# A change to a kernel

A Trainium2 kernel in Tile. Each change is traced through the code before it is run; then its result is given, and at the end why.

## The inputs

From the reference program:

~~~python
D_MODEL = 1024
BATCH = 1
SEQ = 512
DEPTH = 2
CHUNK = 64
D_RWKV = D_MODEL // 2
RWKV_HEAD = 64
RWKV_HEADS = D_RWKV // RWKV_HEAD
LORA_W = 64
LORA_A = 64
LORA_V = 32
LORA_G = 160
RWKV_GN_EPS = 64e-5
D_MLSTM = D_MODEL // 2
MLSTM_HEADS = 4
MLSTM_HEAD = D_MLSTM // MLSTM_HEADS
CONV_W = 4
MLSTM_NORM_EPS = 1e-5
D_FF = ((8 * D_MODEL // 3 + 255) // 256) * 256
NORM_EPS = 1e-6
HALF = 0.5
RW_SPLITS = (D_RWKV, D_RWKV, D_RWKV, LORA_W, LORA_A, LORA_G)
ML_SPLITS = (D_MLSTM, D_MLSTM, D_MLSTM, D_MLSTM, MLSTM_HEADS, MLSTM_HEADS)
N_RW_IN = 3 * D_RWKV + LORA_W + LORA_A + LORA_G
N_ML_IN = 4 * D_MLSTM + 2 * MLSTM_HEADS
N_GATE = 2 * D_MODEL
N_IN = N_RW_IN + N_ML_IN + N_GATE
kernel_name = "hybrid_rwkv7_mlstm_macaron"
~~~

The reference program's inputs, by name, type and shape:

~~~text
x: float32 [1, 512, 1024]
ffn1_norm: float32 [2, 1024]
ffn1_w_in: float32 [2, 1024, 5632]
ffn1_w_out: float32 [2, 2816, 1024]
mix_norm: float32 [2, 1024]
w_in: float32 [2, 1024, 5928]
shift_mu: float32 [2, 1824]
rw_w0: float32 [2, 512]
rw_w_up: float32 [2, 64, 512]
rw_a0: float32 [2, 512]
rw_a_up: float32 [2, 64, 512]
rw_g_up: float32 [2, 160, 512]
rw_k_k: float32 [2, 512]
rw_k_a: float32 [2, 512]
rw_r_k: float32 [2, 8, 64]
rw_gn_w: float32 [2, 512]
rw_gn_b: float32 [2, 512]
vres_down: float32 [1, 1024, 32]
vres_up: float32 [1, 32, 512]
vres_bias: float32 [1, 512]
ml_conv_w: float32 [2, 4, 1024]
ml_conv_b: float32 [2, 1024]
ml_i_bias: float32 [2, 4]
ml_f_bias: float32 [2, 4]
ml_norm_w: float32 [2, 512]
br_a: float32 [2, 512, 1024]
br_b: float32 [2, 512, 1024]
w_out: float32 [2, 1024, 1024]
ffn2_norm: float32 [2, 1024]
ffn2_w_in: float32 [2, 1024, 5632]
ffn2_w_out: float32 [2, 2816, 1024]
final_norm: float32 [1024]
~~~

## The kernel

This version passes the check below. Parts that the changes do not touch are left out, as marked.

~~~python
import math
from contextlib import ExitStack
import numpy as np
import concourse.bacc as bacc
import concourse.bass as bass
import concourse.tile as tile
from concourse import mybir
from concourse.bass_utils import run_bass_kernel_spmd
F32 = mybir.dt.float32
F32R = mybir.dt.float32r
AF = mybir.ActivationFunctionType
ALU = mybir.AluOpType
PSUM = bass.MemoryType.PSUM
DRAM = bass.MemoryType.DRAM
P = 128
D = 1024
T = 512
L = 2
FF = 2816
KD = D // P
KF = FF // P
NH = 8
CH = 64
NC = T // CH
EXPM05 = math.exp(-0.5)
RMS_EPS = 1e-6
GN_EPS = 64e-5
LN_EPS = 1e-5
ML0 = 1824
G0 = 3880
WIN_TILES = (
# ... lines 32 to 40 left out
def _swap(start):
    out = []
    for i in range(4):
        out += list(range(start + 128 * i + 64, start + 128 * i + 128))
        out += list(range(start + 128 * i, start + 128 * i + 64))
    return out
def _win_columns():
    tiles = {}
# ... lines 49 to 66 left out
_COLS = {}
def _col(name, n):
    _COLS[name] = (_COLS["_n"], n)
    _COLS["_n"] += n
# ... lines 71 to 78 left out
NCOL = _COLS.pop("_n")
def _layout(inp):
    inp = {k: np.ascontiguousarray(v) for k, v in inp.items()}
# ... lines 82 to 84 left out
    def blocks(w):
        k, n = w.shape
        return w.reshape(k // P, P, n // P, P).transpose(2, 1, 0, 3)
# ... lines 88 to 106 left out
    sw = np.array(_swap(0))
# ... lines 108 to 110 left out
    vec = np.zeros((L, P, NCOL), f)
    def put(l, name, v):
        s, n = _COLS[name]
        vec[l, :, s : s + n] = np.asarray(v).reshape(n, P).T
    for l in range(L):
# ... lines 116 to 134 left out
        if l > 0:
            put(l, "vb", inp["vres_bias"][l - 1][sw])
        put(l, "cw", inp["ml_conv_w"][l])
        put(l, "cb", inp["ml_conv_b"][l])
        put(l, "nw", inp["ml_norm_w"][l])
        b = np.zeros(P, f)
        b[32:36] = inp["ml_i_bias"][l]
        b[64:68] = inp["ml_f_bias"][l]
        put(l, "ifb", b)
    out["vec"] = vec
    out["fin"] = np.ascontiguousarray(inp["final_norm"].reshape(KD, P).T)
    mats = np.zeros((L, P, 3, 512), f)
    for l in range(L):
        mats[l, 0:64, 0] = inp["rw_w_up"][l]
        mats[l, 64:128, 0] = inp["rw_a_up"][l]
        mats[l, :, 1] = inp["rw_g_up"][l][0:128][:, sw]
        mats[l, 0:32, 2] = inp["rw_g_up"][l][128:160][:, sw]
        if l > 0:
            mats[l, 96:128, 2] = inp["vres_up"][l - 1][:, sw]
    out["mats"] = mats
    r = np.arange(P)
    half = r // 64
    cst = np.zeros((P, 8, P), f)
    cst[:, 0] = np.eye(P)
    cst[:, 1] = 1.0 / D
    cst[:, 2] = (half[:, None] == half[None, :]).astype(f)
    cst[:, 3] = (half[:, None] != half[None, :]).astype(f)
    cst[:, 4] = cst[:, 2] / 64.0
    s = (r % 64)[:, None]
    t = np.arange(64)[None, :]
    sign = np.where(half == 0, -1.0, 1.0)[:, None]
    cst[:, 5, 0:64] = (s < t) * sign
    cst[:, 5, 64:128] = s <= t
    cst[:, 6, 0:64] = s == t
    out["cst"] = cst
    big = np.zeros((P, 2, 512), f)
    big[:, 0] = (np.arange(512) % CH != 0).astype(f)[None]
    for h in range(4):
        big[32 + h, 1, 128 * h : 128 * h + 128] = 1.0
    out["big"] = big
    out["tid"] = np.tile(np.eye(32, dtype=f).reshape(32, 4, 8).transpose(1, 0, 2), (32, 1, 1))
    return out
_SHAPES = {
    "xt": (P, KD, T),
    "f1i": (L, KF, 2, P, KD * P), "f1o": (L, KD, P, KF * P),
    "f2i": (L, KF, 2, P, KD * P), "f2o": (L, KD, P, KF * P),
    "wi": (L, len(WIN_TILES), P, KD * P), "br": (L, KD, P, KD * P), "wo": (L, KD, P, KD * P),
    "vec": (L, P, NCOL), "fin": (P, KD), "mats": (L, P, 3, 512),
    "cst": (P, 8, P), "big": (P, 2, 512), "tid": (P, 32, 8),
}
ORDER = "P0 R0 G0 X0 P1 I0 M0 X1 O0 P2 I1 G1 X2 H0 M1 O1 P3 I2 G2 X3 H1 M2 O2 I3 G3 H2 M3 O3 H3"
POOL_EVERY = 1000000
AHEAD = 0
class Scope:
    def __init__(self, tc, side=None):
        self.tc, self.held, self.side = tc, [], side
    def tile(self, shape, dtype, name):
        t = self.tc.tile(list(shape), dtype, name=name, side=self.side)
        self.held.append(t)
        return t.tile
    def close(self):
        for t in reversed(self.held):
            t.free()
        self.held = []
class Trunk:
    def __init__(self, ctx, tc, a, out, dbg=None):
        self.tc, self.nc, self.a, self.out, self.dbg = tc, tc.nc, a, out, dbg or {}
        pool = lambda n, b, **k: ctx.enter_context(tc.tile_pool(name=n, bufs=b, **k))
        self.pw = pool("weights", 3)
        self.nw, self.mixing = 0, False
        self.pt = pool("tmp", 2)
        self.pmm = pool("mm", 3, space=PSUM)
        self.pmx = pool("mx", 5, space=PSUM)
        self.pd = pool("dram", 1, space=DRAM)
        self.keep = Scope(tc)
        nc = self.nc
        k = self.keep.tile
        self.xh = k((P, KD, T), F32R, "xh")
        self.xl = k((P, KD, T), F32R, "xl")
        self.rstd = k((P, T), F32, "rstd")
        self.acc = k((P, T), F32, "acc")
        self.cst = k((P, 8, P), F32, "cst")
        self.big = k((P, 2, 512), F32, "big")
        self.fin = k((P, KD), F32, "fin")
        self.tid = k((P, 32, 8), F32, "tid")
        self.vec = [k((P, NCOL), F32, f"vec{l}") for l in range(L)]
        self.k256 = [k((P, 4), F32, f"k256_{l}") for l in range(L)]
        self.eps = k((P, 4), F32, "eps")
        self.onemu = [k((P, 15), F32, f"onemu{l}") for l in range(L)]
        self.residual()
        for i, e in enumerate((RMS_EPS, GN_EPS, LN_EPS)):
            nc.gpsimd.memset(self.eps[:, i : i + 1], e)
        nc.scalar.copy(out=self.eps[:, 3:4], in_=self.eps[:, 0:1])
        nc.sync.dma_start(out=self.vec[0], in_=a["vec"][0])
        first = self.weights(a["f1i"][0, 0, 0], cuts=(0, 2, 4, 6, 8), between=lambda c: [
            nc.sync.dma_start(out=self.h[:, i, :], in_=a["xt"][:, i, :]) for i in ((0,), (1, 2), (3, 4), (5, 6))[c]])
# ... lines 231 to 234 left out
        dram = lambda n, k, s: [self.pd.tile(s, F32, name=f"{n}{i}", tag=f"{n}{i}") for i in range(k)]
# ... lines 236 to 243 left out
    def constants(self):
        nc, a = self.nc, self.a
        nc.sync.dma_start(out=self.vec[1], in_=a["vec"][1])
        nc.sync.dma_start(out=self.big, in_=a["big"])
        nc.sync.dma_start(out=self.fin, in_=a["fin"])
        nc.sync.dma_start(out=self.tid, in_=a["tid"])
        for l in range(L):
            nc.gpsimd.tensor_scalar(out=self.k256[l], in0=self.cols(l, "k_k"), scalar1=256.0, scalar2=None, op0=ALU.mult)
            s0 = _COLS["mu_misc"][0]
            nc.gpsimd.tensor_scalar(out=self.onemu[l], in0=self.vec[l][:, s0 : s0 + 15], scalar1=-1.0, scalar2=1.0, op0=ALU.mult, op1=ALU.add)
    def residual(self):
        self.hs = Scope(self.tc, "right")
        self.h = self.hs.tile((P, KD, T), F32, "h")
    def cols(self, l, name):
        s, n = _COLS[name]
        return self.vec[l][:, s : s + n]
    def col(self, l, name, i=0):
        s, n = _COLS[name]
        return self.vec[l][:, s + i : s + i + 1]
    def dump(self, name, ap):
        if name in self.dbg:
            d = self.dbg[name]
            self.nc.sync.dma_start(out=d if len(ap.shape) == 2 else d.rearrange("p (c t) -> p c t", c=NC), in_=ap)
    def mm(self, name="mm"):
        return self.pmm.tile([P, 512], F32, name=name, tag="mm")
    def mx(self, name="mx"):
        return self.pmx.tile([P, 512], F32, name=name, tag="mx")
    def tmp(self, name, bufs=2):
        return self.pt.tile([P, 512], F32, name=name, tag=name, bufs=bufs)
    def weights(self, src, nk=KD, cuts=None, between=lambda c: None):
        nc = self.nc
        raw = self.pw.tile([P, KD * P], F32, name="wraw", tag="wraw", bufs=2)
        hi = self.pw.tile([P, KD * P], F32R, name="whi", tag="whi", bufs=2)
        lo = self.pw.tile([P, KD * P], F32R, name="wlo", tag="wlo", bufs=2)
# ... lines 278 to 288 left out
    def product(self, ps, w, k, xh, xl, first, last):
        nc = self.nc
        hi, lo = (t[:, k * P : k * P + P] for t in w)
        nc.tensor.matmul(ps, lhsT=hi, rhs=xh, start=first, stop=False)
        nc.tensor.matmul(ps, lhsT=hi, rhs=xl, start=False, stop=False)
        nc.tensor.matmul(ps, lhsT=lo, rhs=xh, start=False, stop=last)
    def project(self, src, xh=None, xl=None):
        xh, xl = (self.xh, self.xl) if xh is None else (xh, xl)
        w = self.early.pop() if self.early else self.weights(src)
        ps = self.mm()
        for k in range(KD):
            self.product(ps, w, k, xh[:, k, :], xl[:, k, :], k == 0, k == KD - 1)
        return ps
    def split(self, hi, lo, x):
        nc = self.nc
        nc.scalar.copy(out=hi, in_=x)
        nc.vector.tensor_tensor(out=lo, in0=x, in1=hi.bitcast(F32), op=ALU.subtract)
    def feed(self, i, gain):
        nc = self.nc
        h = self.h[:, i, :]
        if gain is not None:
            nc.scalar.activation(out=self.xh[:, i, :], in_=h, func=AF.Copy, scale=gain)
            nc.vector.scalar_tensor_tensor(
                out=self.xl[:, i, :], in0=h, scalar=gain, in1=self.xh[:, i, :].bitcast(F32), op0=ALU.mult, op1=ALU.subtract
            )
    def squares(self, i):
        nc, h = self.nc, self.h[:, i, :]
        if i == 0:
            nc.scalar.activation(out=self.acc, in_=h, func=AF.Square)
        else:
            sq = self.tmp("sq", 1)
            nc.scalar.activation(out=sq, in_=h, func=AF.Square)
            eng = nc.vector if i == KD - 1 else nc.gpsimd
            eng.tensor_tensor(out=self.acc, in0=self.acc, in1=sq, op=ALU.add)
    def rsqrt(self, out, in_, eps, scale=1.0):
        nc = self.nc
        nc.scalar.activation(out=out, in_=in_, func=AF.Ln, bias=eps, scale=scale)
        nc.scalar.activation(out=out, in_=out, func=AF.Exp, scale=-0.5)
    def norm(self):
        nc = self.nc
        ps = self.mx()
        nc.tensor.matmul(ps, lhsT=self.cst[:, 1, :], rhs=self.acc, start=True, stop=True)
        self.rsqrt(self.rstd, ps, self.eps[:, 0:1])
    def ffn(self, l, m, done, first=None):
        nc = self.nc
        win, wout = self.a[f"f{m}i"], self.a[f"f{m}o"]
        sc = Scope(self.tc)
        hh = [sc.tile((P, T), F32R, f"hh{j}") for j in range(KF)]
        hl = [sc.tile((P, T), F32R, f"hl{j}") for j in range(KF)]
# ... lines 338 to 365 left out
    def shifted(self, ps, name, i, out):
        nc = self.nc
        mu = self.col(self.l, name, i)
        s0 = _COLS[name][0] - _COLS["mu_misc"][0] + i
        om = self.onemu[self.l][:, s0 : s0 + 1]
        z = self.zt[self.zi % 2]
        self.zi += 1
        nc.vector.tensor_tensor(out=z[:, 3 : T + 3], in0=ps, in1=self.rstd, op=ALU.mult)
        zp, zc = z[:, 2 : T + 2], z[:, 3 : T + 3]
        if len(out.shape) == 3:
            zp, zc = (x.rearrange("p (c t) -> p c t", c=NC) for x in (zp, zc))
        nc.scalar.activation(out=out, in_=zp, func=AF.Copy, scale=mu)
        nc.vector.scalar_tensor_tensor(out=out, in0=zc, scalar=om, in1=out, op0=ALU.mult, op1=ALU.add)
    def mixers(self, l, done):
        nc = self.nc
        self.l = l
        self.src = {n: self.a["wi"][l, i] for i, n in enumerate(WIN_TILES)}
        src = self.src
        top = Scope(self.tc)
        mats = self.mats = top.tile((P, 3, 512), F32, "mats")
        nc.scalar.dma_start(out=mats, in_=self.a["mats"][l])
        self.zt = [top.tile((P, T + 3), F32, f"zt{i}") for i in range(2)]
        self.zi = 0
        for z in self.zt:
            nc.gpsimd.memset(z[:, 0:3], 0.0)
        zm = self.zm = top.tile((P, T), F32, "zm")
        work = Scope(self.tc)
        self.rwkv_tiles(work)
        self.mlstm_tiles(work)
        ps = self.project(src["misc"])
        self.norm()
        self.shifted(ps, "mu_misc", 0, zm)
        self.rwkv_common()
        steps = {
# ... lines 400 to 409 left out
        gates = [[mg.tile((P, T), F32, f"g{n}{i}") for n in "ab"] for i in range(8)]
        uh = mg.tile((P, KD, T), F32R, "uh")
        ul = mg.tile((P, KD, T), F32R, "ul")
        my = Scope(self.tc)
        yh = [my.tile((P, T), F32R, f"yh{i}") for i in range(8)]
        yl = [my.tile((P, T), F32R, f"yl{i}") for i in range(8)]
# ... lines 416 to 449 left out
    def gate_spilled(self, i):
        nc = self.nc
        for j, n in enumerate("ab"):
            g = self.tmp(f"t{1 + j}", 1)
            nc.vector.tensor_tensor(out=g, in0=self.project(self.src[f"g{n}{i}"]), in1=self.rstd, op=ALU.mult)
            nc.scalar.activation(out=g, in_=g, func=AF.Sigmoid)
            nc.sync.dma_start(out=self.gd[2 * i + j], in_=g)
    def transposes(self, ps, blocks):
        for j, b in enumerate(blocks):
            self.nc.tensor.matmul(ps[:, P * j : P * j + P], lhsT=b, rhs=self.ident, start=True, stop=True, is_transpose=True)
    def mlstm_tiles(self, sc):
        t = lambda s, n: sc.tile(s, F32, n)
        self.m_rc = t((P, T), "rc")
        self.m_gem = t((P, 4, 8), "gem")
        self.m_qk = t((P, 2, T), "qk")
        self.m_v1 = t((P, 4, P + 1), "v1")
        self.m_so = t((P, T), "so")
        self.m_pt = [t((P, T - P * i), f"pt{i}") for i in range(4)]
        self.m_ee = [t((P, T), f"ee{i}") for i in range(2)]
        self.m_hn = t((P, 4, P), "hn")
        self.m_sm = t((P, 4, 16), "sm")
        self.nc.gpsimd.memset(self.m_v1[:, :, P : P + 1], 1.0)
    def mlstm_gates(self):
        nc, l, zm = self.nc, self.l, self.zm
        rc, gem = self.m_rc, self.m_gem
        slab, rt, ru = self.tmp("t1", 1), self.tmp("t0"), self.tmp("t0")
        ifb = self.col(l, "ifb")
        F = slice(64, 68)
        I = slice(32, 36)
        nc.gpsimd.memset(slab, 0.0)
        nc.vector.tensor_scalar(out=rt[F], in0=zm[F], scalar1=ifb[F], scalar2=None, op0=ALU.add)
        nc.scalar.activation(out=ru[F], in_=rt[F], func=AF.Abs)
        nc.scalar.activation(out=ru[F], in_=ru[F], func=AF.Exp, scale=-1.0)
        nc.scalar.activation(out=ru[F], in_=ru[F], func=AF.Ln, bias=1.0)
        nc.vector.tensor_scalar(out=rt[F], in0=rt[F], scalar1=-1.0, scalar2=0.0, op0=ALU.mult, op1=ALU.max)
        nc.vector.tensor_tensor(out=rt[F], in0=rt[F], in1=ru[F], op=ALU.add)
        nc.vector.tensor_tensor_scan(out=ru[F], data0=rt[F], data1=rt[F], initial=0.0, op0=ALU.add, op1=ALU.bypass)
        nc.vector.tensor_copy(out=rt[I], in_=ru[F])
        nc.vector.scalar_tensor_tensor(out=slab[I], in0=zm[I], scalar=ifb[I], in1=rt[I], op0=ALU.add, op1=ALU.add)
        nc.vector.tensor_tensor_scan(out=rc[I], data0=slab[I], data1=slab[I], initial=0.0, op0=ALU.max, op1=ALU.bypass)
        nc.vector.tensor_tensor(out=rt[I], in0=rt[I], in1=rc[I], op=ALU.subtract)
        nc.scalar.activation(out=slab[F], in_=rt[I], func=AF.Exp)
        ps = self.mx()
        self.transposes(ps, [slab[:, P * j : P * j + P] for j in range(4)])
        psv = ps.rearrange("p (j c) -> p j c", j=4)
        nc.vector.tensor_copy(out=gem[:, :, 0:4], in_=psv[:, :, 32:36])
        nc.vector.tensor_copy(out=gem[:, :, 4:8], in_=psv[:, :, 64:68])
    def mlstm_in(self, h):
        nc, l, src = self.nc, self.l, self.src
        for j, n in enumerate("qk"):
            i = 4 * j + h
            z = self.zt[self.zi % 2]
# ... lines 502 to 512 left out
        self.transposes(pv, [z[:, P * j : P * j + P] for j in range(4)])
        nc.scalar.copy(out=self.m_v1[:, :, 0:P], in_=pv.rearrange("p (j c) -> p j c", j=4))
        so = self.m_so
        nc.vector.tensor_tensor(out=so, in0=self.project(src[f"mo{h}"]), in1=self.rstd, op=ALU.mult)
        nc.scalar.activation(out=so, in_=so, func=AF.Sigmoid)
    def mlstm_head(self, h):
        nc, l = self.nc, self.l
        qk, v1, gem, pt = self.m_qk, self.m_v1, self.m_gem, self.m_pt
        I = slice(32, 36)
        pc = self.mx()
        nc.tensor.matmul(pc, lhsT=self.big[I, 1, P * h : P * h + P], rhs=self.m_rc[I], start=True, stop=True)
        for i in range(4):
            n = T - P * i
            e = self.m_ee[i % 2]
            nc.vector.tensor_scalar(out=e[:, :n], in0=pc[:, P * i :], scalar1=gem[:, i, h : h + 1], scalar2=0.0,
                                    op0=ALU.subtract, op1=ALU.max)
            nc.scalar.activation(out=e[:, :n], in_=e[:, :n], func=AF.Exp, scale=-1.0)
            ps = self.mx()
            nc.tensor.matmul(ps[:, :n], lhsT=qk[:, 1, P * i : P * i + P], rhs=qk[:, 0, P * i :], start=True, stop=True)
            p = pt[i]
            nc.vector.scalar_tensor_tensor(out=p, in0=ps[:, :n], scalar=P ** -0.5, in1=e[:, :n], op0=ALU.mult, op1=ALU.mult)
            nc.gpsimd.affine_select(out=p[:, 0:P], in_=p[:, 0:P], pattern=[[1, P]], compare_op=ALU.is_ge,
                                    fill=0.0, base=0, channel_multiplier=-1)
        s, hv = self.m_sm, self.m_hn
        pn = [self.mx(), self.mx()]
        for j in range(4):
            o = pn[j // 2][:, 129 * (j % 2) : 129 * (j % 2) + 129]
            for i in range(j + 1):
                nc.tensor.matmul(o, lhsT=pt[i][:, P * (j - i) : P * (j - i) + P], rhs=v1[:, i, :], start=i == 0, stop=i == j)
        for b in range(2):
            v = pn[b][:, 0:258].rearrange("p (j c) -> p j c", j=2)
            nc.scalar.activation(out=s[:, 2 * b : 2 * b + 2, 0:1], in_=v[:, :, P : P + 1], func=AF.Abs)
        nc.vector.tensor_tensor(out=s[:, :, 0:1], in0=s[:, :, 0:1], in1=gem[:, :, 4 + h : 5 + h], op=ALU.max)
        nc.vector.reciprocal(out=s[:, :, 1:2], in_=s[:, :, 0:1])
        for j in range(4):
# ... lines 548 to 561 left out
    def rwkv_tiles(self, sc):
        t = lambda s, n: sc.tile(s, F32, n)
# ... lines 564 to 573 left out
        for i in range(2):
# ... lines 575 to 577 left out
            s3 = t((P, 16, P), f"s3{i}")
            dc = t((P, NC), f"dc{i}")
            self.r_set.append((avr, mn, rbx, s3, dc))
            for hh in range(2):
                wc = CH * hh
                self.nc.gpsimd.memset(s3[64:128, 8 * hh : 8 * hh + 8, wc : wc + CH], 0.0)
        self.r_gt = t((P, NC, CH), "gt")
        self.r_st = t((P, NC, CH), "st")
        self.r_gn = t((P, T), "gn")
    def rwkv_common(self):
        nc, l, src, wa, sg, zm = self.nc, self.l, self.src, self.r_wa, self.r_sg, self.zm
        self.shifted(self.project(src["wa"]), "mu_wa", 0, wa)
        nc.scalar.activation(out=wa[0:64], in_=wa[0:64], func=AF.Tanh)
        self.shifted(self.project(src["xg"]), "mu_xg", 0, sg)
        nc.scalar.activation(out=sg, in_=sg, func=AF.Sigmoid)
        nc.scalar.activation(out=zm[0:32], in_=zm[0:32], func=AF.Sigmoid)
    def rwkv_in(self, p):
        nc, l, src, mats, wa, zm = self.nc, self.l, self.src, self.mats, self.r_wa, self.zm
        k, a, w, dd, kk, bk = self.r_k, self.r_a, self.r_w, self.r_d, self.r_kk, self.r_bk
        avr, mn, rbx, s3, dc = self.r_set[p % 2]
        chunks = lambda x: x.rearrange("p (c t) -> p c t", c=NC)
        F = slice(P * p, P * p + P)
        a3, v, r = avr[:, :, 0, :], avr[:, :, 1, :], avr[:, :, 2, :]
        d3, k3, w3 = chunks(dd), chunks(kk), chunks(w)
        ps = self.mx()
        nc.tensor.matmul(ps, lhsT=mats[0:64, 0, F], rhs=wa[0:64], start=True, stop=True)
        nc.scalar.activation(out=w, in_=ps, func=AF.Sigmoid, bias=self.col(l, "w0", p))
        ps = self.mx()
        nc.tensor.matmul(ps, lhsT=mats[64:128, 0, F], rhs=wa[64:128], start=True, stop=True)
        nc.scalar.activation(out=a, in_=ps, func=AF.Sigmoid, bias=self.col(l, "a0", p))
        if l > 0:
            ps = self.mx()
            nc.tensor.matmul(ps, lhsT=mats[96:128, 2, F], rhs=zm[96:128], start=True, stop=True)
            vg = self.tmp("ld1", 1)
            nc.scalar.activation(out=vg, in_=ps, func=AF.Sigmoid, bias=self.col(l, "vb", p))
            vf = self.tmp("ld0", 1)
            nc.sync.dma_start(out=vf, in_=self.vfirst[p])
        nc.vector.tensor_tensor_scan(out=w, data0=self.big[:, 0, :], data1=w, initial=0.0, op0=ALU.mult, op1=ALU.add)
        nc.scalar.activation(out=dd, in_=w, func=AF.Exp, scale=-EXPM05)
        nc.scalar.activation(out=w, in_=w, func=AF.Exp, scale=EXPM05)
        nc.gpsimd.tensor_copy(out=dc, in_=d3[:, :, CH - 1])
        nc.vector.tensor_tensor(out=bk[:, :, 0, :], in0=chunks(a), in1=w3, op=ALU.mult)
        nc.vector.tensor_scalar(out=a, in0=a, scalar1=-1.0, scalar2=self.col(l, "k_a", p), op0=ALU.add, op1=ALU.mult)
        self.shifted(self.project(src[f"k{p}"]), "mu_k", p, k)
        nc.scalar.activation(out=kk, in_=k, func=AF.Square, scale=self.col(l, "k_k", p))
        rz = self.project(src[f"r{p}"])
        ps = self.mx()
        nc.tensor.matmul(ps, lhsT=self.cst[:, 2, :], rhs=kk, start=True, stop=True)
        nc.vector.tensor_scalar(out=kk, in0=ps, scalar1=1e-24, scalar2=None, op0=ALU.max)
        nc.scalar.activation(out=kk, in_=kk, func=AF.Ln, scale=65536.0)
        nc.scalar.activation(out=kk, in_=kk, func=AF.Exp, scale=-0.5)
        self.shifted(rz, "mu_r", p, r)
        nc.vector.scalar_tensor_tensor(out=kk, in0=k, scalar=self.k256[l][:, p : p + 1], in1=kk, op0=ALU.mult, op1=ALU.mult)
        nc.vector.tensor_tensor(out=a3[:, :, 1:CH], in0=k3[:, :, 1:CH], in1=d3[:, :, 0 : CH - 1], op=ALU.mult)
        nc.gpsimd.tensor_copy(out=a3[:, :, 0:1], in_=k3[:, :, 0:1])
        nc.vector.tensor_tensor(out=bk[:, :, 0, :], in0=bk[:, :, 0, :], in1=k3, op=ALU.mult)
        nc.vector.scalar_tensor_tensor(out=k, in0=a, scalar=1.0, in1=k, op0=ALU.add, op1=ALU.mult)
        nc.vector.tensor_tensor(out=bk[:, :, 1, :], in0=chunks(k), in1=w3, op=ALU.mult)
        nc.vector.scalar_tensor_tensor(out=chunks(a), in0=r, scalar=self.col(l, "r_k", p), in1=chunks(k), op0=ALU.mult, op1=ALU.mult)
        nc.vector.tensor_tensor(out=r, in0=r, in1=d3, op=ALU.mult)
        self.shifted(self.project(src[f"v{p}"]), "mu_v", p, v)
        if l == 0:
            nc.sync.dma_start(out=chunks(self.vfirst[p]), in_=v)
        else:
            nc.vector.tensor_tensor(out=chunks(vf), in0=chunks(vf), in1=v, op=ALU.subtract)
            nc.vector.tensor_tensor(out=vf, in0=vf, in1=vg, op=ALU.mult)
            nc.vector.tensor_tensor(out=v, in0=v, in1=chunks(vf), op=ALU.add)
    def rwkv_chunks(self, p):
        nc, l, k, a, kk, bk = self.nc, self.l, self.r_k, self.r_a, self.r_kk, self.r_bk
        avr, mn, rbx, s3, dc = self.r_set[p % 2]
        chunks = lambda x: x.rearrange("p (c t) -> p c t", c=NC)
        v, k3 = avr[:, :, 1, :], chunks(kk)
        for q in range(2):
            for hh in range(2):
                R = slice(64 * hh, 64 * hh + 64)
                ps = self.mx()
                ps4 = ps.rearrange("s (c t) -> s c t", c=4)
                for ci in range(4):
                    c = 4 * q + ci
                    nc.tensor.matmul(ps4[:, ci, :], lhsT=bk[R, c, :, :], rhs=avr[R, c, 0:3:2, :], start=True, stop=True)
                n0 = hh * 8 + 4 * q
                m = lambda i: self.cst[:, 5:6, CH * i : CH * i + CH].broadcast_to([P, 4, CH])
                nc.vector.tensor_tensor(out=mn[:, n0 : n0 + 4, :], in0=ps4[:, :, 0:CH], in1=m(0), op=ALU.mult)
                nc.vector.tensor_tensor(out=rbx[:, n0 : n0 + 4, 0:CH], in0=ps4[:, :, CH:], in1=m(1), op=ALU.mult)
        for half in range(2):
            S = slice(32 * half, 32 * half + 32)
            nc.sync.dma_start(out=self.mxd[p][16 * half : 16 * half + 16].rearrange("c s t -> s c t"), in_=mn[S, :, S])
        for q in range(2):
            Q = slice(4 * q, 4 * q + 4)
            ps = self.mx()
            self.transposes(ps, [bk[:, c, :, :] for c in range(4 * q, 4 * q + 4)])
            ps4 = ps.rearrange("s (c f) -> s c f", c=4)
            for hh in range(2):
                nc.scalar.copy(out=rbx[:, 8 * hh + 4 * q : 8 * hh + 4 * q + 4, CH:], in_=ps4[:, :, CH * hh : CH * hh + CH])
            ps = self.mx()
            self.transposes(ps, [avr[:, c, 0:2, :] for c in range(4 * q, 4 * q + 4)])
            ps4 = ps.rearrange("s (c f) -> s c f", c=4)
            for hh in range(2):
                wc, yc = CH * hh, CH - CH * hh
                C = slice(8 * hh + 4 * q, 8 * hh + 4 * q + 4)
                nc.scalar.copy(out=s3[0:64, C, wc : wc + CH], in_=ps4[0:64, :, wc : wc + CH])
                nc.scalar.copy(out=s3[64:128, C, yc : yc + CH], in_=ps4[64:128, :, yc : yc + CH])
        ps = self.mx()
        nc.tensor.matmul(ps, lhsT=self.cst[:, 3, :], rhs=a, start=True, stop=True)
        nc.vector.tensor_tensor(out=k3, in0=chunks(ps), in1=v, op=ALU.mult)
        nc.sync.dma_start(out=self.bonus[p], in_=kk)
    def rwkv_inverse(self, p):
        nc = self.nc
        avr, mn, rbx, s3, dc = self.r_set[p % 2]
        mx, ti, tz, pr, t1p = self.r_mx, self.r_ti, self.r_tz, self.r_pr, self.r_t1p
        for g in range(4):
            nc.sync.dma_start(out=mx[g::4], in_=self.mxd[p])
        nc.gpsimd.memset(mx.rearrange("m j i -> m (j i)")[:, 0::33], 1.0)
        nc.gpsimd.tensor_copy(out=ti, in_=self.tid)
        for i in range(1, 32):
            nc.vector.tensor_tensor(out=pr[:, :, 0 : i + 1], in0=ti[:, 0 : i + 1, :].rearrange("m j c -> m c j"),
                                    in1=mx[:, 0 : i + 1, i].unsqueeze(1).broadcast_to([P, 8, i + 1]), op=ALU.mult)
            nc.vector.tensor_reduce(out=ti[:, i, :], in_=pr[:, :, 0 : i + 1], axis=mybir.AxisListType.X, op=ALU.add)
        nc.vector.tensor_copy(out=tz, in_=ti.rearrange("m j c -> m c j"))
        td, zd = self.td[p], self.zd[p]
        nc.sync.dma_start(out=td, in_=ti[0:64])
        nc.sync.dma_start(out=zd, in_=tz)
        nc.sync.dma_start(out=t1p[0:32].rearrange("j n (g c) -> j n g c", g=4), in_=td.rearrange("(n g) j c -> j n g c", g=4))
        for half in range(2):
            S = slice(32 * half, 32 * half + 32)
            nc.sync.dma_start(out=mn[S, :, S], in_=zd[64 * half : 64 * half + 64].rearrange("(n g) c j -> (g c) n j", g=4))
        ps = self.mx()
        for n in range(16):
            nc.tensor.matmul(ps[32:64, 32 * n : 32 * n + 32], lhsT=mn[0:32, n, 32:64], rhs=t1p[0:32, n, :], start=True, stop=True)
        nc.vector.tensor_copy(out=t1p[32:64], in_=ps[32:64].rearrange("s (n c) -> s n c", n=16))
        ps = self.mx()
        for n in range(16):
            nc.tensor.matmul(ps[0:32, 32 * n : 32 * n + 32], lhsT=t1p[32:64, n, :], rhs=mn[32:64, n, 32:64], start=True, stop=True)
        nc.vector.tensor_copy(out=mn[0:32, :, 32:64], in_=ps[0:32].rearrange("s (n c) -> s n c", n=16))
    def rwkv_out(self, p):
        nc, l, mats, zm, sg = self.nc, self.l, self.mats, self.zm, self.r_sg
        avr, mn, rbx, s3, dc = self.r_set[p % 2]
        gt, st, gn = self.r_gt, self.r_st, self.r_gn
        chunks = lambda x: x.rearrange("p (c t) -> p c t", c=NC)
        y, r = avr[:, :, 0, :], avr[:, :, 2, :]
        for hh in range(2):
            R = slice(64 * hh, 64 * hh + 64)
            O = slice(64 - 64 * hh, 128 - 64 * hh)
            yc = CH - CH * hh
            b0 = 8 * hh
            ps = self.mx()
            for c in range(NC):
                nc.tensor.matmul(ps[0:64, CH * c : CH * c + CH], lhsT=mn[64:128, b0 + c, :], rhs=s3[64:128, b0 + c, yc : yc + CH],
                                 start=True, stop=True)
            nc.scalar.copy(out=s3[0:64, b0 : b0 + 8, yc : yc + CH], in_=chunks(ps[0:64]))
            for q in range(2):
                ps = self.mx()
                ps4 = ps.rearrange("s (c t) -> s c t", c=4)
                for ci in range(4):
                    c = b0 + 4 * q + ci
                    nc.tensor.matmul(ps4[0:64, ci, :], lhsT=mn[0:64, c, :], rhs=s3[0:64, c, :], start=True, stop=True)
                nc.scalar.mul(out=s3[0:64, b0 + 4 * q : b0 + 4 * q + 4, :], in_=ps4[0:64], mul=-1.0)
            for q in range(2):
                ps = self.mx()
                ps4 = ps.rearrange("s (c t) -> s c t", c=4)
                for ci in range(4):
                    c = b0 + 4 * q + ci
                    nc.tensor.matmul(ps4[:, ci, :], lhsT=s3[:, c, :], rhs=rbx[:, c, :], start=True, stop=True)
                Q = slice(4 * q, 4 * q + 4)
                nc.vector.tensor_tensor(out=gt[R, Q, :], in0=ps4[R, :, CH:], in1=self.cst[R, 6:7, 0:CH].broadcast_to([64, 4, CH]), op=ALU.add)
                nc.vector.tensor_tensor(out=r[R, Q], in0=ps4[R, :, 0:CH], in1=r[R, Q], op=ALU.add)
                nc.scalar.copy(out=y[O, Q], in_=ps4[O, :, 0:CH])
        for c in range(NC - 1):
            ps = self.mx()
            for hh in range(2):
                R = slice(64 * hh, 64 * hh + 64)
                yc = CH - CH * hh
                nc.tensor.matmul(ps[R, 0:CH], lhsT=rbx[:, 8 * hh + c, CH:], rhs=s3[:, 8 * hh + c, yc : yc + CH], start=True, stop=c == 0)
                if c > 0:
                    nc.tensor.matmul(ps[R, 0:CH], lhsT=gt[R, c, :], rhs=st[R, c, :], start=False, stop=True)
            nc.vector.tensor_scalar(out=st[:, c + 1, :], in0=ps[:, 0:CH], scalar1=dc[:, c : c + 1], scalar2=None, op0=ALU.mult)
        ps = self.mx()
        for c in range(1, NC):
            for hh in range(2):
                R = slice(64 * hh, 64 * hh + 64)
                O = slice(64 - 64 * hh, 128 - 64 * hh)
                nc.tensor.matmul(ps[O, CH * c : CH * c + CH], lhsT=st[R, c, :], rhs=r[R, c], start=True, stop=True)
        nc.vector.tensor_tensor(out=y[:, 1:], in0=chunks(ps)[:, 1:], in1=y[:, 1:], op=ALU.add)
        self.dump(f"y{l}_{p}", y)
        b = self.tmp("ld0", 1)
        nc.sync.dma_start(out=b, in_=self.bonus[p])
        ps = self.mx()
        nc.tensor.matmul(ps, lhsT=self.cst[:, 4, :], rhs=y, start=True, stop=True)
        nc.vector.tensor_tensor(out=y, in0=y, in1=chunks(ps), op=ALU.subtract)
        nc.scalar.activation(out=chunks(gn), in_=y, func=AF.Square)
        ps = self.mx()
        nc.tensor.matmul(ps, lhsT=self.cst[:, 4, :], rhs=gn, start=True, stop=True)
        self.rsqrt(gn, ps, self.eps[:, 1:2])
        nc.vector.tensor_tensor(out=y, in0=y, in1=chunks(gn), op=ALU.mult)
        nc.vector.tensor_scalar(out=y, in0=y, scalar1=self.col(l, "gn_w", p), scalar2=self.col(l, "gn_b", p), op0=ALU.mult, op1=ALU.add)
        nc.gpsimd.tensor_tensor(out=y, in0=y, in1=chunks(b), op=ALU.add)
        ps = self.mx()
        F = slice(P * p, P * p + P)
        nc.tensor.matmul(ps, lhsT=mats[:, 1, F], rhs=sg, start=True, stop=False)
        nc.tensor.matmul(ps, lhsT=mats[0:32, 2, F], rhs=zm[0:32], start=False, stop=True)
        nc.vector.tensor_tensor(out=y, in0=chunks(ps), in1=y, op=ALU.mult)
        self.dump(f"ya{l}_{p}", y)
        nc.sync.dma_start(out=chunks(self.yd[p]), in_=y)
    def run(self):
        nc = self.nc
        for i in range(KD):
            self.feed(i, self.col(0, "g1", i))
        def begin():
            for i in range(KD):
                sq = self.acc if i == 0 else self.tmp("sq", 1)
                nc.gpsimd.tensor_tensor(out=sq, in0=self.h[:, i, :], in1=self.h[:, i, :], op=ALU.mult)
                if i > 0:
                    nc.gpsimd.tensor_tensor(out=self.acc, in0=self.acc, in1=sq, op=ALU.add)
            self.constants()
        def spill(i, l):
            self.feed(i, self.col(l, "gm", i))
            self.squares(i)
            nc.sync.dma_start(out=self.hd[i], in_=self.h[:, i, :])
        def ready(i, l, name):
            self.feed(i, self.col(l, name, i))
            self.squares(i)
        def scaled(i):
            self.squares(i)
            nc.gpsimd.tensor_scalar(out=self.h[:, i, :], in0=self.h[:, i, :], scalar1=self.fin[:, i : i + 1], scalar2=None, op0=ALU.mult)
# ... lines 802 to 814 left out
def kernel(**inputs):
    arrays = _layout(inputs)
    nc = bacc.Bacc("TRN2", target_bir_lowering=False, num_devices=1)
    a = {n: nc.dram_tensor(n, s, F32, kind="ExternalInput").ap() for n, s in _SHAPES.items()}
    out = nc.dram_tensor("out_0_dram", (D, T), F32, kind="ExternalOutput").ap()
    with tile.TileContext(nc) as tc, ExitStack() as ctx:
        Trunk(ctx, tc, a, out).run()
    r = run_bass_kernel_spmd(nc, [arrays], core_ids=[0])
    return np.ascontiguousarray(r.results[0]["out_0_dram"].T)[None]
~~~

## The check

Each version is built for the chip and then run in the instruction-level simulator with its race detector on. The run must end, and the outputs must be finite and agree with the reference within bounds. A version can fail by a data race, a semaphore race, a deadlock, NaN or inf, wrong values, a read of memory that it has not written, or a refusal by the build. The simulator fills memory that was never written with NaN and refuses most reads of bytes that still belong to an earlier tile. Tile gives a tile its slot at its first write; tiles of one tag take their slots in the order in which the code first writes them, while other ready work may be reordered; a deadlock over slots is found when the kernel is built. The race detector takes semaphore waits and drains, with what follows from them, as order. Queue order serves between TensorE's matmuls and transposes, except in the row-tile case below; on another engine it does not order a compute instruction's write after an earlier compute instruction's read, whatever the distance. It also counts as data races, when nothing orders them, two engines on one PSUM bank and 32-partition quadrant, reads included; two matmuls from different row tiles of one tiling mode into one bank and quadrant; and two Pool instructions in which different Q7 cores both read or both write the same 16 partitions, the cores being counted from each operand's start partition. A wait on an engine's compute instruction covers its earlier compute instructions. Most reads of SBUF or PSUM bytes last written under another tensor's name are refused, padding included.

## Change 1, to the kernel above

~~~diff
--- before.py
+++ after.py
@@ -143,35 +143,37 @@
         put(l, "ifb", b)
     out["vec"] = vec
     out["fin"] = np.ascontiguousarray(inp["final_norm"].reshape(KD, P).T)
-    mats = np.zeros((L, P, 3, 512), f)
+    mats = np.zeros((L, P, 4, 512), f)
     for l in range(L):
         mats[l, 0:64, 0] = inp["rw_w_up"][l]
         mats[l, 64:128, 0] = inp["rw_a_up"][l]
         mats[l, :, 1] = inp["rw_g_up"][l][0:128][:, sw]
-        mats[l, 0:32, 2] = inp["rw_g_up"][l][128:160][:, sw]
+        for q in range(3):
+            mats[l, 32 * q : 32 * q + 32, 2] = inp["rw_g_up"][l][128:160][:, sw]
         if l > 0:
-            mats[l, 96:128, 2] = inp["vres_up"][l - 1][:, sw]
+            for q in range(3):
+                mats[l, 32 * q : 32 * q + 32, 3] = inp["vres_up"][l - 1][:, sw]
     out["mats"] = mats
     r = np.arange(P)
     half = r // 64
-    cst = np.zeros((P, 8, P), f)
-    cst[:, 0] = np.eye(P)
-    cst[:, 1] = 1.0 / D
-    cst[:, 2] = (half[:, None] == half[None, :]).astype(f)
-    cst[:, 3] = (half[:, None] != half[None, :]).astype(f)
-    cst[:, 4] = cst[:, 2] / 64.0
     s = (r % 64)[:, None]
     t = np.arange(64)[None, :]
     sign = np.where(half == 0, -1.0, 1.0)[:, None]
-    cst[:, 5, 0:64] = (s < t) * sign
-    cst[:, 5, 64:128] = s <= t
-    cst[:, 6, 0:64] = s == t
+    cst = np.zeros((P, 4, P), f)
+    cst[:, 0] = np.eye(P)
+    cst[:, 1] = 1.0 / D
+    cst[:, 2, 0:64] = (s < t) * sign
+    cst[:, 2, 64:128] = s <= t
+    cst[:, 3, 0:64] = s == t
     out["cst"] = cst
-    big = np.zeros((P, 2, 512), f)
-    big[:, 0] = (np.arange(512) % CH != 0).astype(f)[None]
+    sel = np.zeros((P, 7, P), f)
+    sel[:, 0] = (half[:, None] == half[None, :]).astype(f)
+    sel[:, 1] = (half[:, None] != half[None, :]).astype(f)
+    sel[:, 2] = sel[:, 0] / 64.0
     for h in range(4):
-        big[32 + h, 1, 128 * h : 128 * h + 128] = 1.0
-    out["big"] = big
+        sel[32 + h, 3 + h] = sel[64 + h, 3 + h] = 1.0
+    out["sel"] = sel
+    out["big"] = np.tile((np.arange(512) % CH != 0).astype(f), (P, 1))
     out["tid"] = np.tile(np.eye(32, dtype=f).reshape(32, 4, 8).transpose(1, 0, 2), (32, 1, 1))
     return out
 _SHAPES = {
@@ -179,8 +181,8 @@
     "f1i": (L, KF, 2, P, KD * P), "f1o": (L, KD, P, KF * P),
     "f2i": (L, KF, 2, P, KD * P), "f2o": (L, KD, P, KF * P),
     "wi": (L, len(WIN_TILES), P, KD * P), "br": (L, KD, P, KD * P), "wo": (L, KD, P, KD * P),
-    "vec": (L, P, NCOL), "fin": (P, KD), "mats": (L, P, 3, 512),
-    "cst": (P, 8, P), "big": (P, 2, 512), "tid": (P, 32, 8),
+    "vec": (L, P, NCOL), "fin": (P, KD), "mats": (L, P, 4, 512),
+    "cst": (P, 4, P), "sel": (P, 7, P), "big": (P, 512), "tid": (P, 32, 8),
 }
 ORDER = "P0 R0 G0 X0 P1 I0 M0 X1 O0 P2 I1 G1 X2 H0 M1 O1 P3 I2 G2 X3 H1 M2 O2 I3 G3 H2 M3 O3 H3"
 POOL_EVERY = 1000000
@@ -213,8 +215,9 @@
         self.xl = k((P, KD, T), F32R, "xl")
         self.rstd = k((P, T), F32, "rstd")
         self.acc = k((P, T), F32, "acc")
-        self.cst = k((P, 8, P), F32, "cst")
-        self.big = k((P, 2, 512), F32, "big")
+        self.cst = k((P, 4, P), F32, "cst")
+        self.sel = k((P, 7, P), F32R, "sel")
+        self.big = k((P, 512), F32, "big")
         self.fin = k((P, KD), F32, "fin")
         self.tid = k((P, 32, 8), F32, "tid")
         self.vec = [k((P, NCOL), F32, f"vec{l}") for l in range(L)]
@@ -247,6 +250,9 @@
         nc.sync.dma_start(out=self.big, in_=a["big"])
         nc.sync.dma_start(out=self.fin, in_=a["fin"])
         nc.sync.dma_start(out=self.tid, in_=a["tid"])
+        raw = self.pw.tile([P, KD * P], F32, name="wraw", tag="wraw", bufs=2)
+        nc.sync.dma_start(out=raw[:, 0 : 7 * P], in_=a["sel"].rearrange("p a b -> p (a b)"))
+        nc.scalar.copy(out=self.sel.rearrange("p a b -> p (a b)"), in_=raw[:, 0 : 7 * P])
         for l in range(L):
             nc.gpsimd.tensor_scalar(out=self.k256[l], in0=self.cols(l, "k_k"), scalar1=256.0, scalar2=None, op0=ALU.mult)
             s0 = _COLS["mu_misc"][0]
@@ -298,6 +304,17 @@
         ps = self.mm()
         for k in range(KD):
             self.product(ps, w, k, xh[:, k, :], xl[:, k, :], k == 0, k == KD - 1)
+        return ps
+    def high(self):
+        return self.pt.tile([P, 512], F32R, name="sq", tag="sq", bufs=1)
+    def sums(self, m, x):
+        nc = self.nc
+        hi, lo = self.high(), self.pt.tile([P, 512], F32R, name="sl", tag="sl", bufs=1)
+        shaped = (lambda y: y.rearrange("p (c t) -> p c t", c=NC)) if len(x.shape) == 3 else (lambda y: y)
+        self.split(shaped(hi), shaped(lo), x)
+        ps = self.mx()
+        nc.tensor.matmul(ps, lhsT=self.sel[:, m, :], rhs=hi, start=True, stop=False)
+        nc.tensor.matmul(ps, lhsT=self.sel[:, m, :], rhs=lo, start=False, stop=True)
         return ps
     def split(self, hi, lo, x):
         nc = self.nc
@@ -382,8 +399,15 @@
         self.src = {n: self.a["wi"][l, i] for i, n in enumerate(WIN_TILES)}
         src = self.src
         top = Scope(self.tc)
-        mats = self.mats = top.tile((P, 3, 512), F32, "mats")
-        nc.scalar.dma_start(out=mats, in_=self.a["mats"][l])
+        mats = self.mats = top.tile((P, 2, 512), F32, "mats")
+        nc.scalar.dma_start(out=mats, in_=self.a["mats"][l, :, 0:2])
+        self.low = []
+        for q in range(1 if l == 0 else 2):
+            raw, lw, lx = self.tmp("t0"), top.tile((96, 512), F32R, f"lw{q}"), top.tile((96, T), F32R, f"lx{q}")
+            nc.scalar.dma_start(out=raw[0:96], in_=self.a["mats"][l, 0:96, 2 + q])
+            nc.scalar.copy(out=lw, in_=raw[0:96])
+            nc.vector.tensor_tensor(out=lw[64:96], in0=raw[64:96], in1=lw[64:96].bitcast(F32), op=ALU.subtract)
+            self.low.append((lw, lx))
         self.zt = [top.tile((P, T + 3), F32, f"zt{i}") for i in range(2)]
         self.zi = 0
         for z in self.zt:
@@ -459,19 +483,18 @@
             self.nc.tensor.matmul(ps[:, P * j : P * j + P], lhsT=b, rhs=self.ident, start=True, stop=True, is_transpose=True)
     def mlstm_tiles(self, sc):
         t = lambda s, n: sc.tile(s, F32, n)
-        self.m_rc = t((P, T), "rc")
+        self.m_rc = sc.tile((P, T), F32R, "rc")
         self.m_gem = t((P, 4, 8), "gem")
         self.m_qk = t((P, 2, T), "qk")
         self.m_v1 = t((P, 4, P + 1), "v1")
         self.m_so = t((P, T), "so")
         self.m_pt = [t((P, T - P * i), f"pt{i}") for i in range(4)]
         self.m_ee = [t((P, T), f"ee{i}") for i in range(2)]
-        self.m_hn = t((P, 4, P), "hn")
         self.m_sm = t((P, 4, 16), "sm")
         self.nc.gpsimd.memset(self.m_v1[:, :, P : P + 1], 1.0)
     def mlstm_gates(self):
         nc, l, zm = self.nc, self.l, self.zm
-        rc, gem = self.m_rc, self.m_gem
+        rc, gem = self.tmp("t2", 1), self.m_gem
         slab, rt, ru = self.tmp("t1", 1), self.tmp("t0"), self.tmp("t0")
         ifb = self.col(l, "ifb")
         F = slice(64, 68)
@@ -487,6 +510,7 @@
         nc.vector.tensor_copy(out=rt[I], in_=ru[F])
         nc.vector.scalar_tensor_tensor(out=slab[I], in0=zm[I], scalar=ifb[I], in1=rt[I], op0=ALU.add, op1=ALU.add)
         nc.vector.tensor_tensor_scan(out=rc[I], data0=slab[I], data1=slab[I], initial=0.0, op0=ALU.max, op1=ALU.bypass)
+        self.split(self.m_rc[I], self.m_rc[F], rc[I])
         nc.vector.tensor_tensor(out=rt[I], in0=rt[I], in1=rc[I], op=ALU.subtract)
         nc.scalar.activation(out=slab[F], in_=rt[I], func=AF.Exp)
         ps = self.mx()
@@ -520,7 +544,8 @@
         qk, v1, gem, pt = self.m_qk, self.m_v1, self.m_gem, self.m_pt
         I = slice(32, 36)
         pc = self.mx()
-        nc.tensor.matmul(pc, lhsT=self.big[I, 1, P * h : P * h + P], rhs=self.m_rc[I], start=True, stop=True)
+        for i, R in enumerate((I, slice(64, 68))):
+            nc.tensor.matmul(pc, lhsT=self.sel[R, 3 + h, :], rhs=self.m_rc[R], start=i == 0, stop=i == 1)
         for i in range(4):
             n = T - P * i
             e = self.m_ee[i % 2]
@@ -533,7 +558,7 @@
             nc.vector.scalar_tensor_tensor(out=p, in0=ps[:, :n], scalar=P ** -0.5, in1=e[:, :n], op0=ALU.mult, op1=ALU.mult)
             nc.gpsimd.affine_select(out=p[:, 0:P], in_=p[:, 0:P], pattern=[[1, P]], compare_op=ALU.is_ge,
                                     fill=0.0, base=0, channel_multiplier=-1)
-        s, hv = self.m_sm, self.m_hn
+        s, hv = self.m_sm, pt[0].rearrange("p (j c) -> p j c", j=4)
         pn = [self.mx(), self.mx()]
         for j in range(4):
             o = pn[j // 2][:, 129 * (j % 2) : 129 * (j % 2) + 129]
@@ -583,7 +608,6 @@
                 self.nc.gpsimd.memset(s3[64:128, 8 * hh : 8 * hh + 8, wc : wc + CH], 0.0)
         self.r_gt = t((P, NC, CH), "gt")
         self.r_st = t((P, NC, CH), "st")
-        self.r_gn = t((P, T), "gn")
     def rwkv_common(self):
         nc, l, src, wa, sg, zm = self.nc, self.l, self.src, self.r_wa, self.r_sg, self.zm
         self.shifted(self.project(src["wa"]), "mu_wa", 0, wa)
@@ -591,6 +615,12 @@
         self.shifted(self.project(src["xg"]), "mu_xg", 0, sg)
         nc.scalar.activation(out=sg, in_=sg, func=AF.Sigmoid)
         nc.scalar.activation(out=zm[0:32], in_=zm[0:32], func=AF.Sigmoid)
+        hi = self.high()
+        for (lw, lx), R in zip(self.low, (slice(0, 32), slice(96, 128))):
+            nc.scalar.copy(out=hi[R], in_=zm[R])
+            nc.vector.tensor_tensor(out=lx[32:64], in0=zm[R], in1=hi[R].bitcast(F32), op=ALU.subtract)
+            nc.scalar.copy(out=lx[0:32], in_=zm[R])
+            nc.scalar.copy(out=lx[64:96], in_=zm[R])
     def rwkv_in(self, p):
         nc, l, src, mats, wa, zm = self.nc, self.l, self.src, self.mats, self.r_wa, self.zm
         k, a, w, dd, kk, bk = self.r_k, self.r_a, self.r_w, self.r_d, self.r_kk, self.r_bk
@@ -607,12 +637,13 @@
         nc.scalar.activation(out=a, in_=ps, func=AF.Sigmoid, bias=self.col(l, "a0", p))
         if l > 0:
             ps = self.mx()
-            nc.tensor.matmul(ps, lhsT=mats[96:128, 2, F], rhs=zm[96:128], start=True, stop=True)
+            lw, lx = self.low[1]
+            nc.tensor.matmul(ps, lhsT=lw[:, F], rhs=lx, start=True, stop=True)
             vg = self.tmp("ld1", 1)
             nc.scalar.activation(out=vg, in_=ps, func=AF.Sigmoid, bias=self.col(l, "vb", p))
             vf = self.tmp("ld0", 1)
             nc.sync.dma_start(out=vf, in_=self.vfirst[p])
-        nc.vector.tensor_tensor_scan(out=w, data0=self.big[:, 0, :], data1=w, initial=0.0, op0=ALU.mult, op1=ALU.add)
+        nc.vector.tensor_tensor_scan(out=w, data0=self.big, data1=w, initial=0.0, op0=ALU.mult, op1=ALU.add)
         nc.scalar.activation(out=dd, in_=w, func=AF.Exp, scale=-EXPM05)
         nc.scalar.activation(out=w, in_=w, func=AF.Exp, scale=EXPM05)
         nc.gpsimd.tensor_copy(out=dc, in_=d3[:, :, CH - 1])
@@ -621,8 +652,7 @@
         self.shifted(self.project(src[f"k{p}"]), "mu_k", p, k)
         nc.scalar.activation(out=kk, in_=k, func=AF.Square, scale=self.col(l, "k_k", p))
         rz = self.project(src[f"r{p}"])
-        ps = self.mx()
-        nc.tensor.matmul(ps, lhsT=self.cst[:, 2, :], rhs=kk, start=True, stop=True)
+        ps = self.sums(0, kk)
         nc.vector.tensor_scalar(out=kk, in0=ps, scalar1=1e-24, scalar2=None, op0=ALU.max)
         nc.scalar.activation(out=kk, in_=kk, func=AF.Ln, scale=65536.0)
         nc.scalar.activation(out=kk, in_=kk, func=AF.Exp, scale=-0.5)
@@ -656,7 +686,7 @@
                     c = 4 * q + ci
                     nc.tensor.matmul(ps4[:, ci, :], lhsT=bk[R, c, :, :], rhs=avr[R, c, 0:3:2, :], start=True, stop=True)
                 n0 = hh * 8 + 4 * q
-                m = lambda i: self.cst[:, 5:6, CH * i : CH * i + CH].broadcast_to([P, 4, CH])
+                m = lambda i: self.cst[:, 2:3, CH * i : CH * i + CH].broadcast_to([P, 4, CH])
                 nc.vector.tensor_tensor(out=mn[:, n0 : n0 + 4, :], in0=ps4[:, :, 0:CH], in1=m(0), op=ALU.mult)
                 nc.vector.tensor_tensor(out=rbx[:, n0 : n0 + 4, 0:CH], in0=ps4[:, :, CH:], in1=m(1), op=ALU.mult)
         for half in range(2):
@@ -677,8 +707,7 @@
                 C = slice(8 * hh + 4 * q, 8 * hh + 4 * q + 4)
                 nc.scalar.copy(out=s3[0:64, C, wc : wc + CH], in_=ps4[0:64, :, wc : wc + CH])
                 nc.scalar.copy(out=s3[64:128, C, yc : yc + CH], in_=ps4[64:128, :, yc : yc + CH])
-        ps = self.mx()
-        nc.tensor.matmul(ps, lhsT=self.cst[:, 3, :], rhs=a, start=True, stop=True)
+        ps = self.sums(1, a)
         nc.vector.tensor_tensor(out=k3, in0=chunks(ps), in1=v, op=ALU.mult)
         nc.sync.dma_start(out=self.bonus[p], in_=kk)
     def rwkv_inverse(self, p):
@@ -712,7 +741,7 @@
     def rwkv_out(self, p):
         nc, l, mats, zm, sg = self.nc, self.l, self.mats, self.zm, self.r_sg
         avr, mn, rbx, s3, dc = self.r_set[p % 2]
-        gt, st, gn = self.r_gt, self.r_st, self.r_gn
+        gt, st, gn = self.r_gt, self.r_st, self.acc
         chunks = lambda x: x.rearrange("p (c t) -> p c t", c=NC)
         y, r = avr[:, :, 0, :], avr[:, :, 2, :]
         for hh in range(2):
@@ -739,7 +768,7 @@
                     c = b0 + 4 * q + ci
                     nc.tensor.matmul(ps4[:, ci, :], lhsT=s3[:, c, :], rhs=rbx[:, c, :], start=True, stop=True)
                 Q = slice(4 * q, 4 * q + 4)
-                nc.vector.tensor_tensor(out=gt[R, Q, :], in0=ps4[R, :, CH:], in1=self.cst[R, 6:7, 0:CH].broadcast_to([64, 4, CH]), op=ALU.add)
+                nc.vector.tensor_tensor(out=gt[R, Q, :], in0=ps4[R, :, CH:], in1=self.cst[R, 3:4, 0:CH].broadcast_to([64, 4, CH]), op=ALU.add)
                 nc.vector.tensor_tensor(out=r[R, Q], in0=ps4[R, :, 0:CH], in1=r[R, Q], op=ALU.add)
                 nc.scalar.copy(out=y[O, Q], in_=ps4[O, :, 0:CH])
         for c in range(NC - 1):
@@ -761,12 +790,10 @@
         self.dump(f"y{l}_{p}", y)
         b = self.tmp("ld0", 1)
         nc.sync.dma_start(out=b, in_=self.bonus[p])
-        ps = self.mx()
-        nc.tensor.matmul(ps, lhsT=self.cst[:, 4, :], rhs=y, start=True, stop=True)
+        ps = self.sums(2, y)
         nc.vector.tensor_tensor(out=y, in0=y, in1=chunks(ps), op=ALU.subtract)
         nc.scalar.activation(out=chunks(gn), in_=y, func=AF.Square)
-        ps = self.mx()
-        nc.tensor.matmul(ps, lhsT=self.cst[:, 4, :], rhs=gn, start=True, stop=True)
+        ps = self.sums(2, gn)
         self.rsqrt(gn, ps, self.eps[:, 1:2])
         nc.vector.tensor_tensor(out=y, in0=y, in1=chunks(gn), op=ALU.mult)
         nc.vector.tensor_scalar(out=y, in0=y, scalar1=self.col(l, "gn_w", p), scalar2=self.col(l, "gn_b", p), op0=ALU.mult, op1=ALU.add)
@@ -774,7 +801,8 @@
         ps = self.mx()
         F = slice(P * p, P * p + P)
         nc.tensor.matmul(ps, lhsT=mats[:, 1, F], rhs=sg, start=True, stop=False)
-        nc.tensor.matmul(ps, lhsT=mats[0:32, 2, F], rhs=zm[0:32], start=False, stop=True)
+        lw, lx = self.low[0]
+        nc.tensor.matmul(ps, lhsT=lw[:, F], rhs=lx, start=False, stop=True)
         nc.vector.tensor_tensor(out=y, in0=chunks(ps), in1=y, op=ALU.mult)
         self.dump(f"ya{l}_{p}", y)
         nc.sync.dma_start(out=chunks(self.yd[p]), in_=y)
~~~

### Trace

1. Hunks in order.
- `_layout`: `mats` gets four planes, with planes 2 and 3 repeated on rows 0:96. `cst` shrinks to four planes, `sel` (7 planes) is new, `big` is 2-D. `_SHAPES` follows.
- `__init__`, `constants`: `sel` is F32R, loaded through tag `wraw` and a ScalarE copy.
- `high`, `sums`: tags `sq` (F32R, bufs 1) and `sl`, two matmuls into one `mx` bank.
- `mixers`: `mats` has two planes. `lw`, `lx` are (96, 512) F32R, `lw` staged through tag `t0`.
- `mlstm_tiles`, `mlstm_gates`: `m_rc` is F32R, `rc` moves to tag `t2`, and a `split` writes `m_rc[I]` and `m_rc[F]`.
- `mlstm_head`: two matmuls into `pc`, and `hv` becomes a view of `pt[0]`.
- `rwkv_common`: fills `lx`.
- `rwkv_in`, `rwkv_chunks`, `rwkv_out`: `sums`, `low`, renumbered `cst` planes, `gn` becomes `self.acc`.

2. Constants. Do the indices follow the renumbering? Old planes 5 and 6 become 2 and 3, and the readers use `cst[:, 2:3, ...]` and `cst[R, 3:4, 0:CH]`. Old planes 2, 3, 4 become `sel` 0, 1, 2, matching `sums(0, kk)`, `sums(1, a)` and `sums(2, ·)`. The values 0, 1 and 1/64 are exact under rounding. The load fills 7·128 = 896 of the 1024 columns of `raw`, and the copy reads the same 896. ScalarE does the cast to F32R, so the sync DMA stays F32 to F32. The lines of `weights` that cycle `wraw` are left out. The new tile's only reader is the copy directly after its write.

3. `low` set-up. At l = 0, q = 0 loads plane 2. At l = 1, q = 0 and 1 load planes 2 and 3, one `t0` slot each of two. The DMA writes `raw[0:96]`, and only rows 0:96 are read. In the subtraction, `raw[64:96]` and `lw[64:96]` both start at partition 64. Afterwards `lw` is [W hi; W hi; W lo].

4. `rwkv_common`. For R = 0:32, `hi[R]` is written by the copy before it is read. `in0=zm[R]` and `in1=hi[R]` both start at 0, and the output starts at 32. For R = 96:128 both inputs start at 96. `lx` becomes [x hi; x lo; x hi] with all 96 rows written. The product gives hi·hi + hi·lo + lo·hi, which is the scheme of `product`. `self.low[1]` is read only under `l > 0`, where it exists. In `rwkv_out` the K = 128 matmul and the K = 96 matmul both start at partition 0, so they are not different row tiles.

5. Tag `sq`, one slot. The `hi` of `rwkv_common` is last read inside that method. Each `sums` writes `hi` and `lo`, and the two matmuls right after read them. Can a slot cycle form? Every tile's readers come before the next tile's first write in code order, so none shows. For 3-D `y`, `shaped` gives [128, 8, 64] over all 512 columns. Both matmuls have K = 128 from partition 0 with `start` True then False, one group in one bank.

6. `mlstm_gates`, the new `split(self.m_rc[I], self.m_rc[F], rc[I])`. It expands to a ScalarE copy into `m_rc[32:36]`, then `tensor_tensor(out=m_rc[64:68], in0=rc[32:36], in1=m_rc[32:36])`. Both inputs start at 32, so the refusal for differing input partitions does not apply. The scan writes `rc[I]` first. `t2` has one slot, and `rc` is last read by the subtraction into `rt[I]` on the next line. Rows 32:36 and 64:68 are the only rows of `m_rc` that are read later.

7. `mlstm_head`, the pair into `pc`:
`nc.tensor.matmul(pc, lhsT=self.sel[R, 3 + h, :], rhs=self.m_rc[R], start=i == 0, stop=i == 1)`.
For h = 0, trip i = 0 has operands on partitions 32:36, K = 4, M = 128, N = 512, and `start=True`. Trip i = 1 has operands on 64:68 with `start=False`. For h = 3 the rows are the same, with plane 6 holding ones in rows 35 and 67. The arithmetic gives hi + lo of row h, as intended.

Are these two different row tiles? The Trainium skill, TensorE: Matmul & The Clock Gate, states that the row of the tile position comes from where `lhsT` and `rhs` start in SBUF, and that small-K matmuls at partitions 32i land in distinct row groups and run concurrently. The tiles are therefore (32, 0) and (64, 0). Both have K = 4 and M = 128, which is one tiling mode. Both write all 128 partitions and all 512 columns of `pc`, so one bank and all four quadrants.

8. What orders them? They are neighbours on TensorE. The first waits on the ScalarE copy and the slot. The second waits on the VectorE subtraction, which follows from that copy and not from the first matmul. No instruction of another engine stands between them that waits on the first. The Trainium skill, PSUM — Partial Sum Buffer, states that different row tiles may not access one bank at once, that software has to synchronise them, and that such writes collide. Tile gives two TensorE instructions queue order only, and the check does not accept queue order across row tiles. The old code had a single matmul here. The passing code has pairs from rows 0 and 64. In the final `ps[O, ...]` loop each row tile writes its own quadrants. In the state loop the 128-row matmuls are of another tiling mode, and the two 64-row ones go to disjoint quadrants. Neither shares mode, bank and quadrant as this pair does. The race arises at `H0` of layer 0 on every schedule.

9. `hv` as `pt[0]`. `pt[0]` is (128, 512), and the view is [128, 4, 128], the shape of the removed `hn`. Its readers are the `pn` matmuls with i = 0 for j = 0 to 3. The writes of `hv` are in the left-out lines 548 to 561, which come after those matmuls in the code. It is the same tile, so Tile tracks the write after those reads.

10. `gn = self.acc`. `norm()` reads `acc` early in `mixers`, before any `O` step. Each `rwkv_out` rewrites it fully with the Square. `squares(0)` overwrites `acc` before it accumulates. Its timing against `O3` rests on left-out lines of `mixers`, and `O3` lies after `H0` in `ORDER`.

11. Space, per partition. Removed: `cst` 2 KiB, `big` 2, `mats` 2, `hn` 2, `gn` 2, for 10 KiB. Added: `sel` 3.5 KiB, `sl` 2, and `lw` with `lx` 4 at l = 0 or 8 at l = 1. `t2` already exists through `gate_spilled`. The net is +3.5 KiB at l = 1. The total cannot be formed, because the tiles of `rwkv_tiles` are left out.

12. Ranking. A refusal by the build would come first, either for space or for F32R operands at a row offset. On the latter the Trainium skill does not say, and no printed line shows it, so it stays possible only. The steps before `H0` in layer 0 closed in steps 2 to 6. The pair in steps 7 and 8 does not depend on the schedule. The forecast is that the detector reports a data race between the two row-tile matmuls into `pc` at the first `mlstm_head`.

Verdict before the run: it fails with a data race (chance of passing: 8 in 100).

### Result

The version failed with a data race.

~~~text
PsumBankConflict: PSUM bank conflict (core 0): PE WRITE(mx_4381) and the earlier PE WRITE(mx_4381) both use PSUM bank 5, partitions 0-31, and nothing orders them: the earlier instruction is PE instruction #2475 and engine PE is only synchronized with PE instructions through #2460. PSUM collision: two Tensor Engine matmuls from different row tiles (stationary operands at SBUF partitions 32 and 64, tiling mode 32x128) write the same PSUM bank quadrant (partitions 0-127 and 0-127) without ordering. The PE array runs different row tiles of one tiling mode concurrently; on trn2 this is NRT error 1004 (PSUM_COLLISION) at 4 or more fp32 columns per matmul and silently wrong sums at 1-2 columns.
Prior Instruction I-4382 :  PE Matmult wait:S[Activation_49]>=272 out=[dt.float32@mx_4381_set:[[512, 128], [1, 512]]] in=[dt.float32r@rc_2914_set+16384:[[512, 4], [1, 512]], dt.float32r@sel_92_set+29056:[[896, 4], [1, 128]]] start_tensor_calc=True stop_tensor_calc=False tile_size=(32, 128) tile_position=(32, 0) 
Current Instruction I-4383 :  PE Matmult out=[dt.float32@mx_4381_set:[[512, 128], [1, 512]]] in=[dt.float32r@rc_2914_set+32768:[[512, 4], [1, 512]], dt.float32r@sel_92_set+57728:[[896, 4], [1, 128]]] start_tensor_calc=False stop_tensor_calc=True tile_size=(32, 128) tile_position=(64, 0)  update:S[PE_49]+=2
~~~

## Trying a fix

Steps 7 and 8 found this: instructions I-4382 and I-4383 are the pair into `pc`, tile positions (32, 0) and (64, 0), mode 32x128, `mx_4381`, bank 5. One full-height matmul removes the second row tile; the unwritten rows of `m_rc` then need zeros.

~~~diff
--- before.py
+++ after.py
@@ -501,4 +501,5 @@
         I = slice(32, 36)
         nc.gpsimd.memset(slab, 0.0)
+        nc.scalar.copy(out=self.m_rc, in_=slab)
         nc.vector.tensor_scalar(out=rt[F], in0=zm[F], scalar1=ifb[F], scalar2=None, op0=ALU.add)
         nc.scalar.activation(out=ru[F], in_=rt[F], func=AF.Abs)
@@ -545,6 +546,5 @@
         I = slice(32, 36)
         pc = self.mx()
-        for i, R in enumerate((I, slice(64, 68))):
-            nc.tensor.matmul(pc, lhsT=self.sel[R, 3 + h, :], rhs=self.m_rc[R], start=i == 0, stop=i == 1)
+        nc.tensor.matmul(pc, lhsT=self.sel[:, 3 + h, :], rhs=self.m_rc, start=True, stop=True)
         for i in range(4):
             n = T - P * i
~~~

One matmul from partition 0 leaves no second writer of `pc`. Plane `3 + h` of `sel` holds ones only in rows 32 + h and 64 + h, so it still sums hi and lo; the other 120 rows of `m_rc` are zero, not NaN. No tile is added. Tile orders the copy before the `split` and before the later writes of `slab`. The remaining risk is a later fault, in left-out lines or layer 1. Chance of passing: 83 in 100.

The patched version passed the check.

The run confirms the repair in the simulator: one matmul per head writes `pc`, so no second row tile remains. The patched version was not run on a chip. It cures the fault, giving up the two K = 4 matmuls for one of K = 128, plus a whole-tile ScalarE copy in `mlstm_gates`. The hi and lo split of `rc` stays. The other hunks passed only together, so none is proven alone.

## Why change 1 failed

The rule is in the message and on the PSUM page that step 8 names: different row tiles of one tiling mode may not write one bank and quadrant unsynchronised, whatever `start` and `stop` say. The earlier kernel had one matmul here, so no pair existed. A chip would meet the collision too: that page gives error 1004 from 4 fp32 columns, and these matmuls write 512.

The trace in hindsight. Steps 7 and 8 decided it, by the real cause. Step 8, "The second waits on the VectorE subtraction", does not match the message: I-4383 is printed with no wait. Step 12, "The steps before `H0` in layer 0 closed in steps 2 to 6", is false on the trace's own reading of `ORDER`: `O0` precedes `H0`, and its `gn = self.acc` is treated in step 10. That reading rests on the left-out `steps` table; steps 9 and 10 also rested on left-out lines. Step 9 names only the `pn` matmuls as readers of `pt[0]`; the `affine_select` reads its first 128 columns too, earlier in the code. The build accepted the space and the F32R operands at partitions 32 and 64. The patched version keeps `hv` on `pt[0]` and `gn` on `self.acc`, which settles them for the simulator only.

To carry over. Where two matmuls write the same PSUM bank and quadrant, whether or not they accumulate, compare the start partitions of their operands: different row tiles of one tiling mode are not ordered by the TensorE queue and need other synchronisation. If the pair is merged into one full-height matmul, check that every newly read row is written first.
